# A change to a kernel

A Trainium2 kernel in raw Bass. Each change is traced through the code before it is run; then its result is given, and at the end why.

## The inputs

From the reference program:

~~~python
D_MODEL = 1024
BATCH = 1
SEQ = 256
DEPTH = 2
CHUNK = 64
HEAD_DIM = 64
RWKV_HEADS = 8
SB_HEADS = 8
RWKV_W = RWKV_HEADS * HEAD_DIM
SB_W = SB_HEADS * HEAD_DIM
D_MIX = RWKV_W + SB_W
DECAY_RANK = 32
ICLR_RANK = 32
VRES_RANK = 32
GATE_RANK = 96
D_FF = 3584
N_EXPERTS = 8
TOP_K = 2
SB_BLOCK = 128
NORM_EPS = 1e-6
LNX_EPS = 64e-5
DECAY_SCALE = math.exp(-0.5)
kernel_name = 'hybrid_rwkv7_stickbreaking_moe_block'
_drawn_inputs = setup_inputs
def setup_inputs(seed: int = 0) -> dict:
    key = jax.random.key(seed)
    ks = jax.random.split(key, DEPTH + 1)
    params = {'x': jax.random.normal(ks[0], (BATCH, SEQ, D_MODEL), jnp.float32)}
    for l in range(DEPTH):
        params.update(_init_layer(ks[l + 1], l))
    return params
def setup_inputs(seed=0):
    import zlib
    import numpy as np
    out = dict(_drawn_inputs(seed))
    spreads = {}
    factors = {}
    for name, (base, spread) in spreads.items():
        noise = np.random.default_rng([zlib.crc32(name.encode()), seed]).standard_normal(out[name].shape)
        drawn = base * np.exp(spread * noise) if base else spread * noise
        out[name] = __import__('jax').numpy.asarray(drawn.astype(out[name].dtype))
    for name, factor in factors.items():
        out[name] = (out[name] * factor).astype(out[name].dtype)
    return out
~~~

## The kernel

This version passes the check below. Parts that the changes do not touch are left out, as marked.

~~~python
import math
from contextlib import ExitStack
import numpy as np
import concourse.bass as bass
import concourse.mybir as mybir
F32, F32R, I32 = mybir.dt.float32, mybir.dt.float32r, mybir.dt.int32
ALU, ACT, AX = mybir.AluOpType, mybir.ActivationFunctionType, mybir.AxisListType
P = 128
TOK, D, F = 256, 1024, 3584
TT = TOK // P
KD = D // P
HD = 64
# ... lines 13 to 23 left out
FT = 256
# ... lines 25 to 43 left out
sq_done ms_done rstd_done xn_ready xT_mm xT_act xT_dve
mw_loaded0 mw_loaded1 mw_loaded2 mw_loaded3 wo_loaded w_hi w_lo proj_mm shift_act shifted sb_copied lw_ready
# ... lines 46 to 60 left out
dve_step act_step pool_step""".split()
class Stream:
    def __init__(self, s, part, token_tiles, slot0, credit):
        self.T, self.slot0, self.credit = token_tiles, slot0, credit
# ... lines 65 to 77 left out
def build(nc, a, out):
    with ExitStack() as ctx:
        s = {n: ctx.enter_context(nc.semaphore(n)) for n in SIGNALS}
        mw_loaded = [s[f"mw_loaded{i}"] for i in range(4)]
        bank = [ctx.enter_context(nc.psum_tensor(f"bank{i}", [P, 512], F32)) for i in range(8)]
# ... lines 83 to 101 left out
        xT_hi, = place(at, ("xT_hi", [KD, TOK], F32R))
        at = top[0]
        xT_lo, = place(at, ("xT_lo", [KD, TOK], F32R))
# ... lines 105 to 135 left out
        xg_hi, xg_small, y_small = place(starts["xT_hi"], ("xg_hi", [KD, BIG], F32R),
# ... lines 137 to 163 left out
        w_lo, = place(starts["raw_gu"], ("w_lo", [2, KD, 2 * FT], F32R))
# ... lines 165 to 205 left out
        def post_tmp(m, t, half):
            return scr[:, t, half] if m == 2 else xn_half(t, half)
        ff = Stream(s, "ff_", 2, 1, 0)
        def each_pair(eng, step):
            step(0, False, True)
            eng.wait_ge(s["table_ready"], 2)
            last_pair = eng.value_load(table[0:1, LAST_AT:LAST_AT + 1], min_val=NE // 2 - 1,
                                       max_val=MAX_PAIRS - 1)
            with eng.Fori(1, last_pair) as i:
                step(i, False, False)
            step(last_pair, True, False)
            return last_pair
        FIRST_BIG_BANKS = (3, 4)
        def first_big(j):
            return bank[FIRST_BIG_BANKS[j]][:, 0:4 * BIG].rearrange("p (k n) -> p k n", n=BIG)
        SCATTER_BANKS, LAST_BANKS, LAST_SEL_BANK = (2, 7, 3, 4), (2, 0, 3, 4), 1
        def merge_no(l, level, r):
            return (l * (LEVELS - 1) + level - 1) * 2 + r
        halves = [slice(i * HD, (i + 1) * HD) for i in range(2)]
        def chunk(c):
            return slice(c * HD, (c + 1) * HD)
        def head(h):
            return slice(h * HD, (h + 1) * HD)
        def pair_of_heads(g):
            return slice(g * P, (g + 1) * P)
        Y_BANKS, G_BANKS, AT_BANKS, BK_BANKS = (2, 0), (3, 1), (4, 0), (4, 5, 4)
        def squares(of, r):
            return of[:, r].rearrange("p h q n -> p (h q) n")
        def direct(r):
            return ddT[:, r, 0].rearrange("p h q n -> p (h q) n")[:, :, 0:HB]
        def turned(r):
            return ddT[:, r, 0].rearrange("p h q n -> p (h q) n")[:, :, HB:HD]
        def whole(r):
            return ddT[:, r, 1].rearrange("p h q n -> p (h q) n")
        def level_no(l, level, r):
            return (l * (LEVELS - 2) + level - 1) * 2 + r
        def turned_no(l, level, r):
            return (l * (LEVELS - 1) + level) * 2 + r
        def compact(b):
# ... lines 245 to 251 stand in the diff
        block = ctx.enter_context(nc.Block())
        PIECES = 13
        PRODUCED = (2, 4, 6, 8, 10, 12, 14, 16, 18, 20, 22, 23, 25)
        PROJ = PRODUCED[-1]
        def piece_width(l, p):
            return width(l) - 3 * RW if p == 6 else FT
        def piece_at(l, p):
            return p * FT if p <= 6 else width(l) + (p - 7) * FT
        def piece_slot(l, p):
            return (p + 2 * l) % 4
        def piece_load(l, p):
            return sum(piece_slot(m, q) == piece_slot(l, p) for m in range(l + 1) for q in range(PIECES)
                       if (m, q) <= (l, p))
        def piece_used(eng, l, p):
            eng.wait_ge(s["proj_mm"], PROJ * l + PRODUCED[p])
        def in_raw(of, l, p):
# ... lines 268 to 274 stand in the diff
        def load_rows(eng, l):
            eng.wait_ge(s["prepared"], l + 1)
            nl = width(l) - 3 * RW - LO_WA
            def row(name, count, ap):
                eng.dma_start(rows[l][ROW[name]:ROW[name] + count], ap).then_inc(s["params_loaded"], 16)
            row("mu", 12, L("mu", l)[0:3 * RW].rearrange("(r p) -> r p", p=P))
            eng.dma_start(rows[l][12:13, 0:LO_WA], L("mu", l)[3 * RW:3 * RW + LO_WA].unsqueeze(0)
                          ).then_inc(s["params_loaded"], 16)
            eng.dma_start(rows[l][13:14, 0:nl], L("mu", l)[3 * RW + LO_WA:width(l)].unsqueeze(0)
                          ).then_inc(s["params_loaded"], 16)
            for name in ("decay0", "iclr0", "k_k", "k_a", "lnx_g", "lnx_b", "sb_g") + ("vres0",) * l:
                row(name, G, L(name, l).rearrange("(r p) -> r p", p=P))
            row("r_k", G, L("r_k", l).rearrange("(r q) p -> r (q p)", q=2))
            row("mix_pre", KD, L("mix_pre", l).rearrange("(r p) -> r p", p=P))
            row("ffn_pre", KD, L("ffn_pre", l).rearrange("(r p) -> r p", p=P))
        @block.sync
        def _(sp):
            sp.dma_start(x[:], a["x"][0].rearrange("(t p) d -> p t d", p=P)).then_inc(s["x_loaded"], 16)
            def mixer_loads(l):
                for p in range(PIECES):
                    if p >= 4:
                        piece_used(sp, l, p - 4)
                    elif l == 1:
                        sp.wait_ge(s["ff_gu_lo"], 2 * (NF - 1 + p // 2))
                    src = L("w_in", l)[:, piece_at(l, p):piece_at(l, p) + piece_width(l, p)]
                    sp.dma_start(in_raw(raw_gu, l, p), src.rearrange("(k p) n -> p k n", p=P)
                                 ).then_inc(mw_loaded[piece_slot(l, p)], 16)
                    if l == 0 and p == 3:
                        sp.wait_ge(s["params_loaded"], 16 * 13)
                        load_rows(sp, 1)
                for half in range(2):
                    piece_used(sp, l, 11 + half)
                    sp.dma_start(raw_gu[:, (9 * l + 7 + half) % 2],
                                 L("w_out", l)[:, half * RW:(half + 1) * RW].rearrange("(k p) n -> p k n", p=P)
                                 ).then_inc(s["wo_loaded"], 16)
            def load_gu(q, slot, wg, wu, f):
                for n, w in enumerate((wg, wu)):
                    sp.dma_start(raw_gu[:, slot, :, n * FT:(n + 1) * FT],
                                 w.rearrange("(k p) n -> p k n", p=P)[:, :, bass.ds(f * FT, FT)]
                                 ).then_inc(q.gu_loaded[slot], 16)
# ... lines 315 to 318 left out
            def slot_ff(f):
                return (f + ff.slot0) % 2
            dense = [L("ff_gate", 0), L("ff_up", 0), L("ff_down", 0)]
            for f in range(2):
                out_half_used(sp, 0, f)
                load_gu(ff, slot_ff(f), dense[0], dense[1], f)
            sp.wait_ge(s["yT_done"], NC)
            load_d(ff, slot_ff(0), dense[2], 0)
            for f in range(2, 4):
                sp.wait_ge(s["ff_gu_lo"], 2 * (f - 1))
                load_gu(ff, slot_ff(f), dense[0], dense[1], f)
                if f > 2:
                    sp.wait_ge(s["ff_d_lo"], f - 2)
                load_d(ff, slot_ff(f - 1), dense[2], f - 1)
            with sp.Fori(2, NF // 2) as j:
                for v in range(2):
                    sp.wait_ge(s["ff_gu_lo"], 4 * j + 2 * v - 2)
                    load_gu(ff, slot_ff(v), dense[0], dense[1], 2 * j + v)
                    sp.wait_ge(s["ff_d_lo"], 2 * j + v - 2)
                    load_d(ff, slot_ff(v + 1), dense[2], 2 * j + v - 1)
            sp.wait_ge(s["ff_d_lo"], NF - 2)
            load_d(ff, slot_ff(NF - 1), dense[2], NF - 1)
            mixer_loads(1)
            out_half_used(sp, 1, 0)
            def load_columns(name, slot, w, u):
# ... lines 344 to 346 left out
                else:
                    for piece in range(2):
                        k = slice(piece * KD // 2, (piece + 1) * KD // 2)
# ... lines 350 to 415 left out
        def _(pool):
# ... lines 417 to 474 left out
            def zero_squares(l):
                nc.gpsimd.memset(keys0[:], 0.0).then_inc(s["squares_zero"], 1)
                pool.wait_ge(s["proj_mm"], PROJ * (l + 1))
# ... lines 478 to 505 left out
        def _(act):
# ... lines 507 to 531 left out
            def norm(n):
                l, gain = n // 2, ROW["ffn_pre" if n % 2 else "mix_pre"]
                for k in range(KD):
# ... lines 535 to 538 left out
                    dst = xT_hi[:, k] if n < 3 else xnT[:, k]
                    nc.scalar.activation(dst, src, ACT.Copy, scale=cols[l][:, gain + k:gain + k + 1]
                                         ).then_inc(s["xT_act"], 1)
            def high_parts(n, t):
                l, gain = n // 2, ROW["ffn_pre" if n % 2 else "mix_pre"]
                for k in range(KD):
                    act.wait_ge(s["xT_mm"], 4 * n + 2 * t + k // 4 + 1)
                    nc.scalar.activation(xT_hi[:, k, t * P:(t + 1) * P], turned_rows(t, k), ACT.Copy,
                                         scale=cols[l][:, gain + k:gain + k + 1]).then_inc(s["xT_act"], 1)
            def split_w(l, p):
                act.wait_ge(mw_loaded[piece_slot(l, p)], 16 * piece_load(l, p))
# ... lines 550 to 553 left out
                nc.scalar.copy(in_hi(l, p), in_raw(raw_gu, l, p)).then_inc(s["w_hi"], 1)
            def mixer(l):
                def block_bank(b, m=P, n=TOK):
                    return bank[4 + b % 4][0:m, 0:n]
                def shift(b):
                    act.wait_ge(s["proj_mm"], PROJ * l + b + 1)
# ... lines 560 to 563 left out
                def copy(b):
                    act.wait_ge(s["proj_mm"], PROJ * l + b + 1 + b // 22)
# ... lines 566 to 631 left out
                def sb_out(p):
                    act.wait_ge(s["o_mm"], l * G + p + 1)
                    for hh, rows_ in enumerate(halves):
                        nc.scalar.copy(yo[rows_, G + p], bank[6 + hh][rows_, 0:TOK]).then_inc(s["o_copied"], 1)
# ... lines 636 to 639 left out
                def keys_copied(r, hh):
# ... lines 641 to 643 left out
                    for i, rows_ in enumerate(quarters):
                        nc.scalar.copy(keys[r][rows_, hh, :, quarters[i % 2]], got[rows_, :, 0:HB])
# ... lines 646 to 655 left out
                def w_copy(c):
                    act.wait_ge(s["w_mm"], NC * l + c + 1)
                    rows_ = halves[c % 2]
                    nc.scalar.copy(wsb[rows_], bank[4 + c // 2][rows_]).then_inc(s["w_copied"], 1)
                def u_copy(c):
                    act.wait_ge(s["u_mm"], NC * l + c + 1)
                    rows_ = halves[c % 2]
                    nc.scalar.copy(uv[rows_, c], bank[0][rows_]).then_inc(s["u_copied"], 1)
# ... lines 664 to 667 left out
                def tok_copies(pair):
                    act.wait_ge(s["tok_mm"], 2 * l + pair + 1)
                    for c in (2 * pair, 2 * pair + 1):
                        rows_ = halves[1 - c % 2]
                        nc.scalar.copy(uv[rows_, c], bank[2 + pair][rows_]).then_inc(s["tok_ready"], 1)
# ... lines 673 to 749 left out
            def mixer_to_dense():
# ... lines 751 to 754 left out
                split_gu(ff, ff.slot0, 0, 1, first=True, pieces=(0,))
                norm_tile(1, 1)
                split_gu(ff, ff.slot0, 0, 1, first=True, pieces=(1,))
# ... lines 758 to 771 left out
            def split_gu(q, slot, tile, load, first=False, pieces=(0, 1)):
                act.wait_ge(q.gu_loaded[slot], load * 32)
                if not first:
                    act.wait_ge(q.gu_mm, tile * q.T - q.T)
                for piece in pieces:
                    k = slice(piece * KD // 2, (piece + 1) * KD // 2)
                    nc.scalar.copy(gu_hi[:, slot, k], raw_gu[:, slot, k]).then_inc(q.gu_hi, 1)
# ... lines 779 to 790 left out
            def tiles(q, f0, load0, u0, local, next_split=True):
                for w in range(2):
                    slot, nxt = (w + q.slot0) % 2, (w + 1 + q.slot0) % 2
                    if next_split or w == 0:
                        split_gu(q, nxt, f0 + w + 1, load0 + 1 + w, first=local + w == 0)
                    for t in range(q.T):
# ... lines 797 to 799 left out
                        if not (local == 0 and w == 0 and t == 0):
                            hT_of(q, u - 1, 1 - v)
                        if t == 0 and w and not next_split:
                            split_d(q, slot, f0 + w, load0 + 1, first=local + w < 2)
                    if next_split or not w:
                        split_d(q, slot, f0 + w, load0 + 1, first=local + w < 2)
# ... lines 806 to 814 left out
            tiles(ff, 0, 0, 0, 0)
            with act.Fori(1, NF // 2 - 1) as j:
                tiles(ff, 2 * j, j, 4 * j, 2)
            tiles(ff, NF - 2, NF // 2 - 1, 2 * NF - 4, 2, next_split=False)
            hT_of(ff, 2 * NF - 1, 1)
# ... lines 820 to 824 left out
            def split_gate(b):
                for piece in range(2):
                    act.wait_ge(s["big_gate_loaded" + "01"[piece]], b * 16 + 16)
                    k = slice(piece * KD // 2, (piece + 1) * KD // 2)
                    nc.scalar.copy(gate_hi[:, k], big_gate[:, k]).then_inc(s["big_gate_hi"], 1)
            def split_up(b):
                for piece in range(2):
                    act.wait_ge(s["big_up_loaded" + "01"[piece]], b * 16 + 16)
                    k = slice(piece * KD // 2, (piece + 1) * KD // 2)
                    nc.scalar.copy(up_hi[:, k], big_up[:, k]).then_inc(s["big_up_hi"], 1)
            def split_down(b):
                act.wait_ge(s["big_down_loaded"], b * 16 + 16)
                for piece in range(2):
                    c = slice(2 * piece, 2 * piece + 2)
                    nc.scalar.copy(down_hi[:, c], big_down[:, c]).then_inc(s["big_down_hi"], 1)
            def gathered(n, j):
                act.wait_ge(s["gather_mm"], n * 3 + j + 1)
                ks = slice(3 * j, min(3 * j + 3, KD))
# ... lines 843 to 914 left out
        def _(dve):
# ... lines 916 to 937 left out
            def norm(n):
                l, gain = n // 2, ROW["ffn_pre" if n % 2 else "mix_pre"]
                for k in range(KD):
# ... lines 941 to 945 left out
                    if n == 0:
                        dve.wait_ge(s["xT_act"], 2 * (k // 2) + 2)
                        STT(xT_lo[:, k], src, col, xT_hi[:, k].bitcast(F32), ALU.mult, ALU.subtract
                            ).then_inc(s["xT_dve"], 1)
                    else:
                        TSop(xnT[:, k], src, col, None, ALU.mult).then_inc(s["xT_dve"], 1)
            def low_parts(n, t):
                l, gain = n // 2, ROW["ffn_pre" if n % 2 else "mix_pre"]
                for k in range(KD):
                    rows_ = slice(t * P, (t + 1) * P)
                    dve.wait_ge(s["xT_act"], XT_DONE[n] + KD * t + 4 * (k // 4) + 4)
                    STT(xT_lo[:, k, rows_], turned_rows(t, k), cols[l][:, gain + k:gain + k + 1],
                        xT_hi[:, k, rows_].bitcast(F32), ALU.mult, ALU.subtract).then_inc(s["xT_dve"], 1)
            def split_w(l, p):
                dve.wait_ge(s["w_hi"], PIECES * l + p + 1)
                TTop(in_raw(w_lo, l, p), in_raw(raw_gu, l, p), in_hi(l, p).bitcast(F32), ALU.subtract
                     ).then_inc(s["w_lo"], 1)
# ... lines 963 to 1136 left out
                for k in range(G):
                    dve.wait_ge(s["rs_done"], 4 * l + k // 2 + 1)
                    STT(yo[:, G + k], yo[:, G + k], col("sb_g", k), sq_sb[:, k * TOK:(k + 1) * TOK], ALU.mult,
                        ALU.mult).then_inc(s["mixed"], 1)
                for i in range(2):
                    dve.wait_ge(s["mean_mm"], 2 * l + i + 1)
                    y2 = yo[:, 2 * i:2 * i + 2]
                    TTop(y2, y2, bank[i][:].rearrange("p (g n) -> p g n", g=2), ALU.subtract
                         ).then_inc(s["centred"], 1)
                dve.wait_ge(s["centred"], 2 * l + 2)
                for k in range(G):
                    dve.wait_ge(s["rs_done"], 4 * l + k // 2 + 3)
                    link(TTop(yo[:, k], yo[:, k], sq_rw[:, k * TOK:(k + 1) * TOK], ALU.mult))
                    link(TSop(yo[:, k], yo[:, k], col("lnx_g", k), col("lnx_b", k), ALU.mult, ALU.add))
                    link(TTop(yo[:, k], yo[:, k], rkv[:, k], ALU.add))
                    TTop(yo[:, k], yo[:, k], gate[:, k], ALU.mult).then_inc(s["mixed"], 1)
            def vscr(g):
                return ddT[:].rearrange("p r k h q n -> p (r k h q n)")[:, g * TOK:(g + 1) * TOK]
            def post_mean(m, t):
                dve.wait_ge(s["post_sq"], 4 * m + 2 * t + 2)
                link(TTop(ms[:, t:t + 1], pss[:, t, 0:1], pss[:, t, 1:2], ALU.add))
                TSop(ms[:, t:t + 1], ms[:, t:t + 1], 1.0 / D, NORM_EPS, ALU.mult, ALU.add
                     ).then_inc(s["post_ms"], 1)
            def post_scale(m, t):
                dve.wait_ge(s["post_rstd"], 2 * m + t + 1)
                dve.wait_ge(s["post_loaded"], 16 * (m + 1))
                for half in range(2):
                    last = STT(post_tmp(m, t, half), post_src(m, t, half), rstd[:, t:t + 1],
                               gpost[:, half * 512:(half + 1) * 512], ALU.mult, ALU.mult)
                link(last)
            def post_add(m, t):
                for half in range(2):
                    last = TTop(x_half(t, half), x_half(t, half), post_tmp(m, t, half), ALU.add)
                last.then_inc(s["x_ready"], 1)
            def post_tile(m, t):
                post_mean(m, t)
                post_scale(m, t)
                post_add(m, t)
            def mixer_to_dense():
                post_tile(0, 0)
# ... lines 1177 to 1185 stand in the diff
                post_mean(1, 0)
                post_scale(1, 0)
                post_mean(1, 1)
                post_add(1, 0)
                post_scale(1, 1)
                norm_mean(2, 0)
                post_add(1, 1)
                norm_scale(2, 0)
                norm_tile(2, 1)
                for t in range(TT):
                    low_parts(2, t)
            def post_then_norm(m):
                for t in range(TT):
                    post_tile(m, t)
                    norm_tile(m + 1, t)
                norm(m + 1)
            def split_gu(q, slot, tile, load, first=False, pieces=(0, 1)):
                for piece in pieces:
                    dve.wait_ge(q.gu_hi, 2 * tile + piece + 1)
                    k = slice(piece * KD // 2, (piece + 1) * KD // 2)
                    TTop(gu_lo[:, slot, k], raw_gu[:, slot, k], gu_hi[:, slot, k].bitcast(F32), ALU.subtract
                         ).then_inc(q.gu_lo, 1)
            def split_d(q, slot, tile, load, first=False):
                dve.wait_ge(q.d_hi, tile + 1)
                TTop(d_lo[:, slot], raw_d[:, slot], d_hi[:, slot].bitcast(F32), ALU.subtract
                     ).then_inc(q.d_lo, 1)
            def h_of(q, u, v):
                dve.wait_ge(q.silu, u + 1)
                TTop(h[:, v], silu[:, v], bank[v][:, FT:2 * FT], ALU.mult).then_inc(q.h_done, 1)
            def hT_of(q, u, v):
                dve.wait_ge(q.hT_hi, u + 1)
                TTop(hT_lo[:, v], bank[2 + v][:, 0:2 * P].rearrange("p (c n) -> p c n", n=P),
                     hT_hi[:, v].bitcast(F32), ALU.subtract).then_inc(q.hT_lo, 1)
            def tiles(q, f0, load0, u0, local, next_split=True):
                for w in range(2):
                    slot, nxt = (w + q.slot0) % 2, (w + 1 + q.slot0) % 2
                    if next_split or w == 0:
                        split_gu(q, nxt, f0 + w + 1, None)
                    for t in range(q.T):
                        v = (w * q.T + t) % 2
                        u = u0 + w * q.T + t
                        h_of(q, u, v)
                        if not (local == 0 and w == 0 and t == 0):
                            hT_of(q, u - 1, 1 - v)
                        if t == 0 and w and not next_split:
                            split_d(q, slot, f0 + w, None)
                    if next_split or not w:
                        split_d(q, slot, f0 + w, None)
# ... lines 1234 to 1240 left out
            for rows_ in halves:
                nc.vector.tensor_copy(score_mask[rows_], up_mask[rows_, :, rows_])
            nc.vector.tensor_reduce(eps[:, 2:4], ident[:].rearrange("p (h a n) -> p a h n", a=2, n=HB), AX.XY, ALU.add)
            link(nc.vector.memset(level_mask[:], 0.0))
            for i, rows_ in enumerate(quarters):
                nc.vector.tensor_copy(first_mask[rows_], wide_masks[rows_, 0, rows_])
                nc.vector.tensor_copy(level_mask[rows_, :, i % 2], wide_masks[rows_, 1:LEVELS - 1, rows_])
                last = nc.vector.tensor_copy(ident2[rows_], ident[rows_, rows_])
# ... lines 1249 to 1253 left out
            tiles(ff, 0, 0, 0, 0)
            with dve.Fori(1, NF // 2 - 1) as j:
                tiles(ff, 2 * j, j, 4 * j, 2)
            tiles(ff, NF - 2, None, 2 * NF - 4, 2, next_split=False)
            hT_of(ff, 2 * NF - 1, 1)
# ... lines 1259 to 1266 left out
            def split_gate(b):
                for piece in range(2):
                    dve.wait_ge(s["big_gate_hi"], b * 2 + piece + 1)
                    k = slice(piece * KD // 2, (piece + 1) * KD // 2)
                    TTop(gate_lo[:, k], big_gate[:, k], gate_hi[:, k].bitcast(F32), ALU.subtract
                         ).then_inc(s["big_gate_lo"], 1)
            def split_up(b):
                for piece in range(2):
                    dve.wait_ge(s["big_up_hi"], b * 2 + piece + 1)
                    k = slice(piece * KD // 2, (piece + 1) * KD // 2)
                    TTop(up_lo[:, k], big_up[:, k], up_hi[:, k].bitcast(F32), ALU.subtract
                         ).then_inc(s["big_up_lo"], 1)
            def split_down(b, pieces=(0, 1)):
                for piece in pieces:
                    dve.wait_ge(s["big_down_hi"], b * 2 + piece + 1)
                    c = slice(2 * piece, 2 * piece + 2)
# ... lines 1283 to 1386 left out
            def select(n):
                for t in range(TT):
                    for at, width_ in ((n, slice(0, BIG)), (n + SMALL_AT, slice(BIG, SEL))):
# ... lines 1390 to 1402 left out
            def gathered(n, j):
                dve.wait_ge(s["xg_small"], n * 3 + j + 1)
                ks = slice(3 * j, min(3 * j + 3, KD))
# ... lines 1406 to 1451 left out
        @block.tensor
        def _(pe):
            mm = nc.tensor.matmul
            def columns(l):
                pe.wait_ge(s["params_loaded"], 16 * (13 + 14 * l))
                nc.tensor.transpose(bank[6 * (1 - l)][:, 0:NROWS], rows[l][0:NROWS, :], ident[0:NROWS, 0:NROWS]
                                    ).then_inc(s["cols_mm"], 1)
            def norm(n):
                for t in range(TT):
                    if n == 0 and t:
                        columns(0)
                    elif t:
                        keep_busy(bank[7], NORM_BUSY[0])
                    pe.wait_ge(s["xn_ready"], 2 * n + t + 1)
                    for k in range(KD):
                        at_c = (k % 2) * TOK + t * P
                        last = nc.tensor.transpose(bank[k // 2][:, at_c:at_c + P],
                                                   xn[:, t, k * P:(k + 1) * P], ident[:])
                        if t and k % 2:
                            last.then_inc(s["xT_mm"], 1)
                if n:
                    keep_busy(bank[7], NORM_BUSY[1])
            def turn_tile(n, t):
                pe.wait_ge(s["xn_ready"], 2 * n + t + 1)
                for k in range(KD):
                    last = nc.tensor.transpose(turned_rows(t, k), xn[:, t, k * P:(k + 1) * P], ident[:])
                    if k % 4 == 3:
                        last.then_inc(s["xT_mm"], 1)
            def mixer(l):
                W = lambda half: raw_gu[:, (9 * l + 7 + half) % 2]
                def split(p):
                    pe.wait_ge(s["w_lo"], PIECES * l + p + 1)
                def project(b, p, c0, m):
                    if l == 0 and b == 2:
                        pe.wait_ge(s["cols_ready"], 1)
                    if b >= 4:
                        if b - 4 < 14:
                            pe.wait_ge(s["shifted"], 14 * l + b - 3)
                        else:
# ... lines 1491 to 1498 stand in the diff
                    last.then_inc(s["proj_mm"], 1)
                    return last
                def project_piece(p, b):
# ... lines 1502 to 1528 stand in the diff
                project(12, 6, 0, LO_WA)
                project(13, 6, LO_WA, low_m(l, 13))
                project_piece(7, 14)
                pe.wait_ge(s["ups_loaded"], [48, 112][l])
                pe.wait_ge(s["lw_ready"], 2 * l + 1)
                for g in range(G):
                    ch = slice(g * P, (g + 1) * P)
                    mm(bank[g][:, 0:TOK], up_dec[0:LO_WA, ch], lw[0:LO_WA, 0], start=True, stop=True)
                    mm(bank[g][:, TOK:2 * TOK], up_icl[0:LO_WA, ch], lw[0:LO_WA, 0], start=True, stop=True
                       ).then_inc(s["upA_mm"], 1)
                project_piece(8, 16)
                pe.wait_ge(s["lw_ready"], 2 * l + 2)
                mg = low_m(l, 13)
                for g in range(G):
                    pe.wait_ge(s["dec_done"], l * G + g + 1)
                    ch = slice(g * P, (g + 1) * P)
                    last = mm(bank[g][:, 0:TOK], up_gate[0:mg, ch], lw[0:mg, 1], start=True, stop=True)
                    if l:
                        last = mm(bank[g][:, TOK:2 * TOK], up_vres[0:mg, ch], lw[0:mg, 1], start=True,
                                  stop=True)
                    last.then_inc(s["upB_mm"], 1)
                split(9)
                project(18, 9, 0, P)
                pe.wait_ge(s["kksq_done"], l + 1)
                pe.wait_ge(s["gate_done"], (l + 1) * G)
                for i in range(2):
                    last = mm(bank[i][:], heads1[:], rn[:, 2 * i:2 * i + 2], start=True, stop=True)
                last.then_inc(s["kkn_mm"], 1)
                project(19, 9, P, P)
                project_piece(10, 20)
                def project_sbv(p):
                    split(p)
                    hi, lo = in_hi(l, p), in_raw(w_lo, l, p)
                    for t in range(TT):
                        pe.wait_ge(s["sb_copied"], 10 * l + 5 + t)
                        tok, o = slice(t * P, (t + 1) * P), bank[6 + t][:, (p - 11) * FT:(p - 10) * FT]
                        for k in range(KD):
                            mm(o, xT_hi[:, k, tok], hi[:, k], start=k == 0, stop=False, skip_group_check=True)
                            mm(o, xT_hi[:, k, tok], lo[:, k], start=False, stop=False, skip_group_check=True)
                            last = mm(o, xT_lo[:, k, tok], hi[:, k], start=False, stop=k == KD - 1,
                                      skip_group_check=True)
                        if p > 11 or t:
                            last.then_inc(s["proj_mm"], 1)
# ... lines 1572 to 1655 left out
                def at_block(hh, q):
                    return slice((4 * hh + q) * HB, (4 * hh + q + 1) * HB)
# ... lines 1658 to 1667 left out
                def y_corner(r):
                    pe.wait_ge(s["dd_ready"], turned_no(l, LEVELS - 2, r) + 1)
                    for hh, q in blocks:
                        for i in range(2):
                            rows_ = quarters[2 * i]
                            last = mm(bank[Y_BANKS[r]][quarters[2 * i + 1], at_block(hh, q)], corner[rows_, r, hh, q, 0:HB],
                                      ddT[rows_, r, 0, hh, q, 0:HB], start=True, stop=True, skip_group_check=True)
# ... lines 1675 to 1691 left out
                def corner_products(r):
                    pe.wait_ge(s["ddT_ready"], turned_no(l, LEVELS - 2, r) + 1)
                    pe.wait_ge(s["y_copied"], merge_no(l, LEVELS - 1, r) + 1)
                    for hh, q in blocks:
                        for i in range(2):
                            rows_ = quarters[2 * i + 1]
                            last = mm(bank[G_BANKS[r]][quarters[2 * i], at_block(hh, q)], ysb[rows_, r, hh, q, 0:HB],
                                      ddT[rows_, r, 0, hh, q, HB:HD], start=True, stop=True, skip_group_check=True)
# ... lines 1700 to 1727 left out
                def u_products(c):
                    pe.wait_ge(s["w_copied"], NC * l + c + 1)
                    rows_ = halves[c % 2]
                    for h in range(2 * G):
                        r, hh, q = h // 4, h % 2, 2 * (h // 2 % 2) + c // 2
                        last = mm(bank[0][rows_, head(h)], ddT[rows_, r, 1, hh, q], wsb[rows_, head(h)], start=True,
# ... lines 1734 to 1809 left out
                u_products(2)
                old_state(2)
                sb_o(3)
                y_out(1)
                y_from_state(2)
                state_products(2)
                pe.wait_ge(s["sq2_done"], 2 * l + 1)
                head_means(sq_sb, 6)
                w_state(3)
                u_products(3)
                y_out(2)
                y_from_state(3)
                y_out(3)
                def project_out(t, half, ks, first=False, final=False):
                    for n, k in enumerate(ks):
                        pe.wait_ge(s["mixed"], l * KD + (k - G if k >= G else k + G) + 1)
                        last = mm(post_src(2 * l, t, half), yo[:, k, t * P:(t + 1) * P],
                                  W(half)[:, k], start=first and n == 0, stop=final and n == len(ks) - 1)
                    if final:
                        last.then_inc(s["wo_mm"], 1)
                recurrent, attended = range(G), range(G, KD)
                pe.wait_ge(s["wo_loaded"], 32 * (l + 1))
                project_out(0, 0, attended, first=True)
                pe.wait_ge(s["yT_done"], (l + 1) * NC)
                for i in range(2):
                    mm(bank[i][:], heads64[:], yo[:, 2 * i:2 * i + 2], start=True, stop=True
                       ).then_inc(s["mean_mm"], 1)
                project_out(0, 1, attended[:-1], first=True)
                pe.wait_ge(s["sq2_done"], 2 * l + 2)
                head_means(sq_rw, 2)
                project_out(0, 1, attended[-1:])
                project_out(1, 0, attended, first=True)
                project_out(0, 0, recurrent, final=True)
                project_out(0, 1, recurrent, final=True)
                project_out(1, 1, attended, first=True)
                project_out(1, 0, recurrent, final=True)
                if l == 0:
                    turn_tile(1, 0)
                project_out(1, 1, recurrent, final=True)
            def first_products(q):
# ... lines 1850 to 1873 stand in the diff
                    lo = xT_lo[:, k, t * P:(t + 1) * P]
                    mm(bank[v][:], hi, gu_hi[:, slot, k], start=k == 0, stop=False)
                    mm(bank[v][:], hi, gu_lo[:, slot, k], start=False, stop=False)
                    last = mm(bank[v][:], lo, gu_hi[:, slot, k], start=False, stop=k == KD - 1)
                last.then_inc(q.gu_mm, 1)
            def transposes(q, u, v):
                pe.wait_ge(q.h_done, u + 1)
                for c in range(2):
                    last = nc.tensor.transpose(bank[2 + v][:, c * P:(c + 1) * P], h[:, v, c * P:(c + 1) * P],
                                               ident[:])
                last.then_inc(q.tr_mm, 1)
            def down_products(q, u, v, slot, tile, wait_split, first, final):
                pe.wait_ge(q.hT_lo, u + 1)
                if wait_split:
                    pe.wait_ge(q.d_lo, tile + 1 + q.credit)
                y0 = 4 + 2 * (v if q.T == 2 else 0)
                for half in range(2):
                    cl = slice(half * 512, (half + 1) * 512)
                    for c in range(2):
                        o = bank[y0 + half][:]
                        st, fi = first and c == 0, final and c == 1
                        mm(o, hT_hi[:, v, c], d_hi[:, slot, c, cl], start=st, stop=False)
                        mm(o, hT_hi[:, v, c], d_lo[:, slot, c, cl], start=False, stop=False)
                        last = mm(o, hT_lo[:, v, c], d_hi[:, slot, c, cl], start=False, stop=fi)
                last.then_inc(q.dn_mm, 1)
            def tiles(q, f0, load0, u0, local, next_split=True):
                for w in range(2):
                    slot = (w + q.slot0) % 2
                    for t in range(q.T):
# ... lines 1903 to 1909 stand in the diff
                            if ul >= 3:
                                pe.wait_ge(q.hT_lo, u - 1)
                            transposes(q, u - 1, 1 - v)
                        if ul >= 2:
                            back = 2 // q.T
                            down_products(q, u - 2, v, (w - back + q.slot0) % 2, f0 + w - back, t == 0,
                                          ul - 2 < q.T, False)
            def tiles_end(q, u_end, f_end):
                pe.wait_ge(q.hT_lo, u_end - 1)
                transposes(q, u_end - 1, 1)
                slot_last = (NF - 1 + q.slot0) % 2
                slot_prev = slot_last if q.T == 2 else 1 - slot_last
                down_products(q, u_end - 2, 0, slot_prev, f_end - 2 // q.T, True, False, True if q.T == 2
                              else False)
                down_products(q, u_end - 1, 1, slot_last, f_end - 1, q.T == 1, False, True)
            def keep_busy(at, products):
                for _ in range(products):
                    mm(at[:, 0:P], ident[:], ident[:], start=True, stop=True, skip_group_check=True)
            pe.wait_ge(s["prepared"], 3)
            norm(0)
            mixer(0)
            tiles(ff, 0, 0, 0, 0)
            with pe.Fori(1, NF // 2 - 1) as j:
# ... lines 1933 to 1940 stand in the diff
            pe.wait_ge(s["xT_dve"], XT_DONE[3] + 4)
            pe.wait_ge(s["router_loaded"], 16)
            for t in range(TT):
                for k in range(KD):
                    last = mm(bank[6][:, t * NE:(t + 1) * NE], xnT[:, k, t * P:(t + 1) * P], router[:, k],
                              start=k == 0, stop=k == KD - 1)
            last.then_inc(s["router_mm"], 1)
            keep_busy(bank[5], ROUTE_BUSY[0])
            pe.wait_ge(s["picks_done"], 1)
            picked = route[:, 6].rearrange("p (t e) -> p t e", t=TT)
            mm(bank[7][:, 0:NE], up_mask[:, 1], picked[:, 0], start=True, stop=True).then_inc(s["small_gate_mm"], 1)
            mm(bank[7][:, NE:2 * NE], ones[:], picked[:, 0], start=True, stop=False).then_inc(s["small_up_mm"], 1)
            mm(bank[7][:, NE:2 * NE], up_mask[:, 1], picked[:, 1], start=False, stop=True
               ).then_inc(s["small_down_mm"], 1)
            mm(bank[7][:, 32:32 + NE], ones[:], picked[:, 0], start=True, stop=False)
            mm(bank[7][:, 32:32 + NE], ones[:], picked[:, 1], start=False, stop=True
               ).then_inc(s["counts_mm"], 1)
            pe.wait_ge(s["hn_ready"], 1)
            def gather(n, j):
                if j == 0:
                    pe.wait_ge(s["sel_done"], n + 2)
                for k in range(3 * j, min(3 * j + 3, KD)):
                    for t in range(TT):
                        last = mm(bank[(0, 1, 5)[j]][:, (k - 3 * j) * SEL:(k - 3 * j + 1) * SEL],
                                  xn[:, t, k * P:(k + 1) * P], sel[:, t], start=t == 0, stop=t == TT - 1)
                return last
            def big_columns(at, hi_w, lo_w, ready, b):
                for k in range(KD):
                    if k % (KD // 2) == 0:
                        pe.wait_ge(s[ready], b * 2 + k // (KD // 2) + 1)
                    o = bank[at][0:BIG]
                    mm(o, xg_hi[:, k], hi_w[:, k], start=k == 0, stop=False)
                    mm(o, xg_hi[:, k], lo_w[:, k], start=False, stop=False)
                    last = mm(o, xg_lo[:, k, 0:BIG], hi_w[:, k], start=False, stop=k == KD - 1)
                return last
            def small_columns(c0, w):
                for k in range(KD):
                    for z in range(2):
                        last = mm(bank[5][z * HD:(z + 1) * HD, c0:c0 + FB // 2], xg_small[:, k],
                                  w[:, k, z * FB // 2:(z + 1) * FB // 2], start=k == 0, stop=k == KD - 1,
# ... lines 1981 to 1994 left out
            def big_rows(b, first, final):
                pe.wait_ge(s["big_hT_lo"], b + 1)
                for c in range(4):
                    if c % 2 == 0:
                        pe.wait_ge(s["big_down_lo"], b * 2 + c // 2 + 1)
                    for half in range(2):
                        cl = slice(half * 512, (half + 1) * 512)
                        o = bank[3 + half][0:BIG]
                        mm(o, hT_big_hi[:, c], down_hi[:, c, cl], start=first and c == 0, stop=False)
                        mm(o, hT_big_hi[:, c], down_lo[:, c, cl], start=False, stop=False)
                        last = mm(o, hT_big_lo[:, c], down_hi[:, c, cl], start=False, stop=final and c == 3)
# ... lines 2006 to 2015 left out
            keep_busy(bank[5], ROUTE_BUSY[1])
# ... lines 2017 to 2047 left out
            def pair_step(i, last, first):
# ... lines 2049 to 2095 left out
                for n in (2, 3, 0, 1) if last else range(4):
                    at = LAST_BANKS[n] if last else SCATTER_BANKS[n]
                    t, rows_ = n // 2, slice((n % 2) * HD, (n % 2 + 1) * HD)
                    mm(bank[at][:], selT_small[rows_, t], y_small[rows_], start=False, stop=True
# ... lines 2100 to 2115 left out
~~~

## The check

Each version is built for the chip and then run in the instruction-level simulator with its race detector on. The run must end, and the outputs must be finite and agree with the reference within bounds. A version can fail by a data race, a semaphore race, a deadlock, NaN or inf, wrong values, a read of memory that it has not written, or a refusal by the build. The simulator fills memory that was never written with NaN and refuses most reads of bytes that still belong to an earlier tile. The race detector takes semaphore waits and drains, with what follows from them, as order. Queue order serves between TensorE's matmuls and transposes, except in the row-tile case below; on another engine it does not order a compute instruction's write after an earlier compute instruction's read, whatever the distance. It also counts as data races, when nothing orders them, two engines on one PSUM bank and 32-partition quadrant, reads included; two matmuls from different row tiles of one tiling mode into one bank and quadrant; and two Pool instructions in which different Q7 cores both read or both write the same 16 partitions, the cores being counted from each operand's start partition. A wait on an engine's compute instruction covers its earlier compute instructions. Most reads of SBUF or PSUM bytes last written under another tensor's name are refused, padding included.

## Change 1, to the kernel above

~~~diff
--- before.py
+++ after.py
@@ -245,7 +245,7 @@
             return bank[b][:, 0:2 * 4 * HB].rearrange("p (b n) -> p b n", n=HB)
         quarters = [slice(i * HB, (i + 1) * HB) for i in range(4)]
         NORM_BUSY, ROUTE_BUSY = (21, 3), (19, 4)
-        DENSE_BUSY, MIXER_BUSY = 30, 50
+        DENSE_BUSY, MIXER_BUSY = 24, (33, 4, 5)
         XT_DONE = (0, KD, 3 * KD, 5 * KD)
         def turned_rows(t, k):
             return bank[2 * t + k // 4][:, k % 4 * P:(k % 4 + 1) * P]
@@ -268,7 +268,7 @@
             slot = piece_slot(l, p)
             return of[:, slot // 2, :, slot % 2 * FT:slot % 2 * FT + piece_width(l, p)]
         def in_hi(l, p):
-            slot = p % 4
+            slot = p % 4 if l else piece_slot(l, p)
             return (w_hi01, w_hi23)[slot // 2][:, slot % 2, :, 0:piece_width(l, p)]
         def out_half_used(eng, l, half):
             eng.wait_ge(s["wo_mm"], 4 * l + 3 + half)
@@ -1177,9 +1177,8 @@
                 norm_tile(1, 0)
                 low_parts(1, 0)
                 post_tile(0, 1)
-                split_gu(ff, ff.slot0, 0, None, pieces=(0,))
                 norm_tile(1, 1)
-                split_gu(ff, ff.slot0, 0, None, pieces=(1,))
+                split_gu(ff, ff.slot0, 0, None)
                 low_parts(1, 1)
             def dense_to_mixer():
                 split_w(1, 0)
@@ -1491,8 +1490,8 @@
                             pe.wait_ge(s["sb_copied"], 10 * l + b - 17)
                     hi, lo, o = in_hi(l, p), in_raw(w_lo, l, p), bank[4 + b % 4][0:m, 0:TOK]
                     for k in range(KD):
-                        if l == 0 and b == 0:
-                            pe.wait_ge(s["xT_dve"], k + 1)
+                        if b == 0:
+                            pe.wait_ge(s["xT_dve"], XT_DONE[2] + KD + k + 1 if l else k + 1)
                         mm(o, hi[:, k, c0:c0 + m], xT_hi[:, k], start=k == 0, stop=False)
                         mm(o, lo[:, k, c0:c0 + m], xT_hi[:, k], start=False, stop=False)
                         last = mm(o, hi[:, k, c0:c0 + m], xT_lo[:, k], start=False, stop=k == KD - 1)
@@ -1502,27 +1501,8 @@
                     split(p)
                     for i in range(2):
                         project(b + i, p, i * P, P)
-                def project_tile(b, t):
-                    hi, lo, cl = in_hi(l, 0), in_raw(w_lo, l, 0), slice(b * P, (b + 1) * P)
-                    rows_ = slice(t * P, (t + 1) * P)
-                    o = bank[4 + b][:, rows_]
-                    for k in range(KD):
-                        pe.wait_ge(s["xT_dve"], XT_DONE[2] + KD * t + k + 1)
-                        mm(o, hi[:, k, cl], xT_hi[:, k, rows_], start=k == 0, stop=False)
-                        mm(o, lo[:, k, cl], xT_hi[:, k, rows_], start=False, stop=False)
-                        last = mm(o, hi[:, k, cl], xT_lo[:, k, rows_], start=False, stop=k == KD - 1)
-                    if t:
-                        last.then_inc(s["proj_mm"], 1)
                 for p in range(6):
-                    if l and p == 0:
-                        split(0)
-                        for b in range(2):
-                            project_tile(b, 0)
-                        turn_tile(2, 1)
-                        for b in range(2):
-                            project_tile(b, 1)
-                    else:
-                        project_piece(p, 2 * p)
+                    project_piece(p, 2 * p)
                     if l == 0 and p == 3:
                         columns(1)
                 split(6)
@@ -1850,24 +1830,26 @@
                 pe.wait_ge(s["xT_dve"], XT_DONE[1] + KD)
                 keep_busy(bank[7], DENSE_BUSY)
                 for k in range(KD):
+                    if k == KD // 2:
+                        turn_tile(1, 1)
                     if k % 4 == 0:
                         pe.wait_ge(q.gu_hi, k // 4 + 1)
                     for of in (xT_hi, xT_lo):
                         mm(bank[0][:], of[:, k, 0:P], gu_hi[:, q.slot0, k], start=k == 0 and of is xT_hi, stop=False)
-                turn_tile(1, 1)
                 for k in range(KD):
                     if k % 4 == 0:
                         pe.wait_ge(q.gu_lo, k // 4 + 1)
                     last = mm(bank[0][:], xT_hi[:, k, 0:P], gu_lo[:, q.slot0, k], start=False, stop=k == KD - 1)
                 last.then_inc(q.gu_mm, 1)
-                pe.wait_ge(s["xT_dve"], XT_DONE[1] + 2 * KD)
-            def gu_products(q, u, v, slot, wait_split, tile, wait_bank):
+            def gu_products(q, u, v, slot, wait_split, tile, wait_bank, wait_rows):
                 if wait_split:
                     pe.wait_ge(q.gu_lo, 2 * tile + 1)
                 if wait_bank:
                     pe.wait_ge(q.h_done, u - 1)
                 t = v
                 for k in range(KD):
+                    if wait_rows:
+                        pe.wait_ge(s["xT_dve"], XT_DONE[1] + KD + k + 1)
                     if wait_split and k == KD // 2:
                         pe.wait_ge(q.gu_lo, 2 * tile + 2)
                     hi = xT_hi[:, k, t * P:(t + 1) * P]
@@ -1903,7 +1885,7 @@
                         i = w * q.T + t
                         v, u, ul = i % 2, u0 + i, local * q.T + i
                         if local or w or t:
-                            gu_products(q, u, v, slot, t == 0, f0 + w, ul >= 2)
+                            gu_products(q, u, v, slot, t == 0, f0 + w, ul >= 2, local == w == 0)
                         else:
                             first_products(q)
                         if ul >= 1:
@@ -1933,8 +1915,10 @@
                 tiles(ff, 2 * j, j, 4 * j, 2)
             tiles(ff, NF - 2, None, 2 * NF - 4, 2)
             tiles_end(ff, 2 * NF, NF)
-            keep_busy(bank[2], MIXER_BUSY)
-            turn_tile(2, 0)
+            keep_busy(bank[2], MIXER_BUSY[0])
+            for t in range(TT):
+                turn_tile(2, t)
+                keep_busy(bank[(2, 7)[t]], MIXER_BUSY[1 + t])
             mixer(1)
             norm(3)
             pe.wait_ge(s["xT_act"], XT_DONE[3] + 4)
~~~

### Trace

1. The hunks in diff order.
 - Constants: `DENSE_BUSY` 30 to 24, `MIXER_BUSY` 50 to the tuple (33, 4, 5).
 - `in_hi`: slot expression for layer 0, in `w_hi01` and `w_hi23`.
 - DVE `mixer_to_dense`: both pieces of `split_gu` now come after `norm_tile(1, 1)`; semaphore `ff_gu_lo`, buffer `gu_lo`.
 - `project`: the per-k wait on `xT_dve` now also serves layer 1, b == 0.
 - `project_tile` and its special case are removed; every piece of the `range(6)` loop goes through `project_piece`.
 - `first_products`: `turn_tile(1, 1)` moves to k == 4 of the first loop (banks 2, 3 while a group is open on bank 0); the trailing wait on `xT_dve` is dropped.
 - `gu_products`: new parameter `wait_rows`, with a wait per k.
 - `tiles`: passes `local == w == 0`.
 - Main sequence: 33 fillers on bank 2, then for each t `turn_tile(2, t)` with 4 fillers on bank 2 or 5 on bank 7.

2. `in_hi`. For l = 0, `piece_slot(0, p)` is `(p + 0) % 4`, which equals `p % 4`. For l = 1 it stays `p % 4`. All 26 addresses are unchanged.

3. DVE order. Could anyone need `ff_gu_lo` before `norm_tile(1, 1)` finishes? Printed waits: SP at f = 2 needs 2, and PE needs 1 in the second loop of `first_products`. ACT performs `split_gu(..., pieces=(0,))`, `norm_tile(1, 1)`, `split_gu(..., pieces=(1,))`, and neither printed split waits on `gu_lo`. The new DVE call waits for `gu_hi` 1 and 2, both issued by ACT without the low parts. The raw slot stays intact, since SP reloads it for f = 2 only after `ff_gu_lo` 2. No cycle here.

4. `first_products`, by hand. PE waits for `xT_dve` 8+8 = 16, runs 24 fillers on bank 7, waits for `gu_hi` 1, and does k = 0..3 into bank 0. At k = 4, `turn_tile(1, 1)` waits for `xn_ready` 2+1+1 = 4, writes banks 2 (k 0..3) and 3 (k 4..7), and raises `xT_mm` to 7 and 8. Then comes the wait for `gu_hi` 2. Could PE and ACT wait on each other? ACT's second split follows its `norm_tile(1, 1)`, whose inputs are x after `post_add(0, 1)`; that needs `project_out(1, 1, ...)`, already earlier in the PE queue. The turn needs nothing from `gu_hi` 2. It closes.

5. Does the transpose inside the open group spoil the sum in bank 0? The Trainium skill's PSUM page says a zero region is one 2 KiB bank by the quadrants written. `turned_rows(1, k)` is `bank[2 + k // 4]`, so bank 0 keeps its bits. The k = 0 product has `start`, all later ones accumulate, and the low loop ends with `stop=k == KD - 1`. All 24 products remain: hi·hi, lo·hi and hi·lo for eight k.

6. Are banks 2 and 3 free at the earlier turn? It no longer follows `gu_hi` 2. The `xn_ready` 4 wait still covers `post_tile(0, 1)`, whose sources are banks 4 and 5; banks 2 and 3 were last used for `head_means(sq_rw, 2)`, and DVE waits for `rs_done` before it raises the `mixed` that `project_out` has waited for ahead of the turn. The helper bodies of `norm_tile` are left out, but the wait used by the turn is the same one.

7. The dropped wait for 24. The next PE code is `gu_products` with local 0, w 0, t 1, so `0 == 0 == 0` is true. Its waits are 8+8+k+1: 17 at k = 0, 20 at k = 3, 24 at k = 7. `low_parts(1, 1)` raises `xT_dve` once per k in order: tile 0 ends at 16, then tile 1's k gives 17+k. The DVE item itself waits for `xT_act` 8+8+4*(k//4)+4, thus 20 or 24, so the matching `xT_hi` column is complete too. Both operands of each product are ordered.

8. Bank 1 in that call: its earlier content is `turned_rows(0, 4..7)`, read before `xT_dve` 16. Afterwards `transposes(q, 0, 0)` writes bank 2, and at that point PE has passed 24, so DVE and ACT have left banks 2 and 3. For w = 1, `0 == 1` is false, but PE already holds 24. For the Fori trips and the last call local is 2, so `wait_rows` is false. The single printed call site has eight arguments for eight parameters.

9. End of the dense part. `keep_busy(bank[2], 33)`: bank 2 was last read for hT of u = 26 or, in general, `u_end - 2`; `down_products(q, u_end - 2, ...)` waits for `hT_lo` `u_end - 1`, so it is free. With NF = 14, `u_end` is 28. Only the count shrinks.

10. `turn_tile(2, 0)` waits for `xn_ready` 5, writes banks 0 and 1, and raises `xT_mm` to 9 and 10. Those banks were read by `h_of` for u 26 and 27, and `transposes` waited for both. Then 4 fillers go to bank 2. ACT's `high_parts(2, 0)` and DVE's `low_parts(2, 0)` read banks 0 and 1 only, so there is no bank conflict in the printed readers. `turn_tile(2, 1)` waits for 6 and writes 2 and 3 afterwards in the same queue, on full rows.

11. The new bank 7 fillers need care. Bank 7 holds the dense result for tile 1, half 1 (y0 = 6). Could ACT or DVE still read it? They come after `xn_ready` 6, hence after `norm_tile(2, 1)`. DVE runs `post_mean(1, 1)` (behind ACT's `post_sq` 4+2+2 = 8), then `post_scale(1, 1)` with `link(last)`, then `post_add(1, 1)`, before that norm tile. The result is consumed first. No filler touches bank 2 after the second turn, which protects the transposed data there.

12. Layer 1 projection. `split(0)` waits for `w_lo` 14. `project(0, 0, 0, P)` waits for `xT_dve` 24+8+k+1: 33, ..., 40. DVE's n = 2 low parts finish tile 0 at 32 and tile 1's k at 33+k, so both column halves of xT at k are ready. b = 1 follows with 40 reached. Banks 4 and 5 held tile 0's dense result, read before that. Can the turn now placed ahead of the projection block DVE or ACT? DVE does `norm_tile(2, 1)` before either `low_parts`, so `xn_ready` 6 does not need a projection. ACT's order here is left out, but its printed transpose and norm helpers need no `proj_mm` of layer 1.

13. Counts. The removed code raised `proj_mm` twice, after the t = 1 halves; `project` raises it twice, for b = 0 and 1. `PROJ * l + b + 1` still matches. `xT_mm` totals 4 per norm, reaching 12, in line with `4 * n + 2 * t + k // 4 + 1`. Layer 0's b = 0 wait is still k+1. The removed block also held `turn_tile(2, 1)`, replaced in the main loop exactly once.

14. Weighing. The riskiest new access is the filler on bank 7, closed by `pe.wait_ge(s["xn_ready"], 2 * n + t + 1)` in `turn_tile(2, 1)`, with the read of tile 1's `xT_lo` by `gu_products` next, closed by the per-k wait. What remains uncertain is in omitted norm bodies, for instance scratch in bank 2. The forecast is a pass.

Verdict before the run: it passes the check (chance of passing: 91 in 100).

### Result

The version passed the check. It also gave the right result on a Trainium2 chip.

## Why change 1 passed

A near version failed with a data race:

~~~text
PsumBankConflict: PSUM bank conflict (core 0): Activation READ(bank4) and the earlier PE WRITE(bank4) both use PSUM bank 4, partitions 0-31, and nothing orders them: the earlier instruction is PE instruction #2476 and engine Activation is only synchronized with PE instructions through #2460.
Prior Instruction I-6803 :  PE Matmult out=[dt.float32@bank4_set:[[512, 128], [1, 128]]] in=[dt.float32@ident_60_set:[[128, 128], [1, 128]], dt.float32@ident_60_set:[[128, 128], [1, 128]]] start_tensor_calc=True stop_tensor_calc=True tile_size=(128, 128) tile_position=(0, 0) 
[cut]
~~~

From that version to this one:

~~~diff
--- before.py
+++ after.py
@@ -1831,8 +1831,8 @@
                 keep_busy(bank[7], DENSE_BUSY)
                 for k in range(KD):
+                    if k == KD // 2:
+                        turn_tile(1, 1)
                     if k % 4 == 0:
                         pe.wait_ge(q.gu_hi, k // 4 + 1)
-                        if k:
-                            turn_tile(1, 1)
                     for of in (xT_hi, xT_lo):
                         mm(bank[0][:], of[:, k, 0:P], gu_hi[:, q.slot0, k], start=k == 0 and of is xT_hi, stop=False)
@@ -1842,6 +1842,5 @@
                     last = mm(bank[0][:], xT_hi[:, k, 0:P], gu_lo[:, q.slot0, k], start=False, stop=k == KD - 1)
                 last.then_inc(q.gu_mm, 1)
-                pe.wait_ge(s["xT_dve"], XT_DONE[1] + 2 * KD)
-            def gu_products(q, u, v, slot, wait_split, tile, wait_bank):
+            def gu_products(q, u, v, slot, wait_split, tile, wait_bank, wait_rows):
                 if wait_split:
                     pe.wait_ge(q.gu_lo, 2 * tile + 1)
@@ -1850,4 +1849,6 @@
                 t = v
                 for k in range(KD):
+                    if wait_rows:
+                        pe.wait_ge(s["xT_dve"], XT_DONE[1] + KD + k + 1)
                     if wait_split and k == KD // 2:
                         pe.wait_ge(q.gu_lo, 2 * tile + 2)
@@ -1885,5 +1886,5 @@
                         v, u, ul = i % 2, u0 + i, local * q.T + i
                         if local or w or t:
-                            gu_products(q, u, v, slot, t == 0, f0 + w, ul >= 2)
+                            gu_products(q, u, v, slot, t == 0, f0 + w, ul >= 2, local == w == 0)
                         else:
                             first_products(q)
@@ -1915,8 +1916,8 @@
             tiles(ff, NF - 2, None, 2 * NF - 4, 2)
             tiles_end(ff, 2 * NF, NF)
-            keep_busy(bank[4], MIXER_BUSY[0])
+            keep_busy(bank[2], MIXER_BUSY[0])
             for t in range(TT):
                 turn_tile(2, t)
-                keep_busy(bank[4], MIXER_BUSY[1 + t])
+                keep_busy(bank[(2, 7)[t]], MIXER_BUSY[1 + t])
             mixer(1)
             norm(3)
~~~

The place most easily broken is where the warm-up products write around the two turns. `keep_busy` writes PSUM, so its bank must have no reader left. `down_products` leaves the dense result in `bank[y0 + half]`: banks 4 and 5 for tile 0, 6 and 7 for tile 1. The near version aimed all three filler runs around the layer 1 turns at `bank[4]`. Its message names an identity matmul writing bank 4 and an Activation read ordered only through PE #2460, not #2476. The read is likely the squaring of tile 0's dense result; its line is not printed.

This version first fills `bank[2]`. The last reader there takes the hT of u = 26, and `pe.wait_ge(q.hT_lo, u_end - 1)` covers it. The same bank serves after `turn_tile(2, 0)`, which writes banks 0 and 1. Bank 7 is filled only after `turn_tile(2, 1)` has waited for `xn_ready` 6. On DVE `post_scale(1, 1)` and `post_add(1, 1)` precede `norm_tile(2, 1)`, so that result has been used, and bank 2, now holding transposed data, is left alone.

The deciding rule, from the check and the PSUM page, is that two engines on one bank and quadrant must be ordered. The moved turn leaves bank 0's open sum intact, and the per-k waits replace the removed wait for 24.

The trace in hindsight. The forecast was right. Steps 9 to 11 decided it: bank 2 free through `hT_lo` 27, bank 7 free through `xn_ready` 6, and no filler on bank 2 after the second turn. Step 7 closed the dropped wait with 17 to 24, and step 12 the layer 1 waits with 33 to 40. Steps 6, 10, 11 and 12 leaned on left-out bodies of the norm and post helpers on ACT and DVE; the pass settles the doubt about their scratch and order in the simulator, and the correct chip run shows the right result there.

To carry over. When warm-up matmuls are added or moved, treat each as a write to its PSUM bank: find the bank's last reader on every engine and the wait the tensor queue has already passed that covers it.
